# A change to a kernel

A Trainium2 kernel in raw Bass. Each change is traced through the code before it is run; then its result is given, and at the end why.

## The inputs

From the reference program:

~~~python
D_MODEL = 1024
BATCH = 1
SEQ = 512
DEPTH = 1
HEAD_DIM = 64
A_HEADS = 8
A_KV = 2
A_GROUP = A_HEADS // A_KV
A_WINDOW = 128
B_HEADS = 8
B_KV = 2
B_GROUP = B_HEADS // B_KV
CMP_LEN = 32
CMP_STRIDE = 16
CMP_HIDDEN = 256
SLC_LEN = 64
SLC_TOPK = 16
B_WINDOW = 512
Q_BLOCK = 128
REL_BUCKETS = 32
REL_MAX_EXACT = 16
REL_MAX_DIST = 128
PEER_HEADS = 8
PEER_KEYS = 128
PEER_EXPERTS = PEER_KEYS * PEER_KEYS
PEER_QDIM = 256
PEER_HALF = PEER_QDIM // 2
PEER_TOPK = 16
PEER_CHUNK = 128
PLE_DIM = 256
EPS = 1e-6
A_QW = A_HEADS * HEAD_DIM
A_KVW = A_KV * HEAD_DIM
B_QW = B_HEADS * HEAD_DIM
B_KVW = B_KV * HEAD_DIM
IN_SPLIT_SIZES = (A_QW, A_KVW, A_KVW, B_QW, B_KVW, B_KVW, B_KVW, B_KVW, B_KVW, B_KVW, 3 * B_HEADS, 2 * D_MODEL)
IN_COLS = sum(IN_SPLIT_SIZES)
kernel_name = "hybrid_swa_nsa_peer_block"
_drawn_inputs = setup_inputs
def setup_inputs(seed: int = 0) -> dict:
    key = jax.random.key(seed)
    ks = jax.random.split(key, 32)
    f32 = jnp.float32
    def nrm(k, shape, scale):
        return jax.random.normal(k, shape, f32) * scale
    L, D = DEPTH, D_MODEL
    return {
        'x': nrm(ks[0], (BATCH, SEQ, D), 1.0),
        'p': nrm(ks[1], (DEPTH, BATCH, SEQ, PLE_DIM), 1.0),
        'g_mix': 1.0 + nrm(ks[2], (L, D), 0.05),
        'w_in': nrm(ks[3], (L, D, IN_COLS), D ** -0.5),
        'a_sink': nrm(ks[4], (L, A_KV, A_GROUP), 0.5),
        'rel_bias': nrm(ks[5], (REL_BUCKETS, A_HEADS + B_HEADS), 0.5),
        'cmp_pos': nrm(ks[6], (L, CMP_LEN, HEAD_DIM), 0.1),
        'cmp_k_w1': nrm(ks[7], (L, CMP_LEN * HEAD_DIM, CMP_HIDDEN), (CMP_LEN * HEAD_DIM) ** -0.5),
        'cmp_k_w2': nrm(ks[8], (L, CMP_HIDDEN, HEAD_DIM), CMP_HIDDEN ** -0.5),
        'cmp_v_w1': nrm(ks[9], (L, CMP_LEN * HEAD_DIM, CMP_HIDDEN), (CMP_LEN * HEAD_DIM) ** -0.5),
        'cmp_v_w2': nrm(ks[10], (L, CMP_HIDDEN, HEAD_DIM), CMP_HIDDEN ** -0.5),
        'w_up_a': nrm(ks[11], (L, A_QW, D), A_QW ** -0.5),
        'w_up_b': nrm(ks[12], (L, B_QW, D), B_QW ** -0.5),
        'w_o': nrm(ks[13], (L, D, D), D ** -0.5),
        'g_ffn': 1.0 + nrm(ks[14], (L, D), 0.05),
        'peer_wq': nrm(ks[15], (L, D, PEER_HEADS * PEER_QDIM), D ** -0.5),
        'peer_k1': nrm(ks[16], (L, PEER_KEYS, PEER_HALF), PEER_HALF ** -0.5),
        'peer_k2': nrm(ks[17], (L, PEER_KEYS, PEER_HALF), PEER_HALF ** -0.5),
        'peer_u': nrm(ks[18], (L, PEER_EXPERTS, D), D ** -0.5),
        'peer_v': nrm(ks[19], (L, PEER_EXPERTS, D), 0.5),
        'g_ple': 1.0 + nrm(ks[20], (L, D), 0.05),
        'w_ple_gate': nrm(ks[21], (L, D, D), D ** -0.5),
        'w_ple': nrm(ks[22], (L, PLE_DIM, D), PLE_DIM ** -0.5),
        'g_final': 1.0 + nrm(ks[23], (D,), 0.05),
    }
def setup_inputs(seed=0):
    import zlib
    import numpy as np
    out = dict(_drawn_inputs(seed))
    spreads = {}
    factors = {'a_sink': 6.374, 'g_ple': 6.548}
    for name, (base, spread) in spreads.items():
        noise = np.random.default_rng([zlib.crc32(name.encode()), seed]).standard_normal(out[name].shape)
        drawn = base * np.exp(spread * noise) if base else spread * noise
        out[name] = __import__('jax').numpy.asarray(drawn.astype(out[name].dtype))
    for name, factor in factors.items():
        out[name] = (out[name] * factor).astype(out[name].dtype)
    return out
~~~

## The kernel

This version passes the check below. Parts that the changes do not touch are left out, as marked.

~~~python
import math
from contextlib import ExitStack
import numpy as np
import concourse.bass as bass
from concourse import mybir
D = 1024
S = 512
P = 128
TILES = S // P
KC = D // P
HALF = 512
DH = 64
HEADS = 8
GROUPS = 2
REP = HEADS // GROUPS
BUCKETS, MAX_EXACT, MAX_DIST = 32, 16, 128
CMP_LEN, CMP_STRIDE, CMP_HID = 32, 16, 256
NCMP = S // CMP_STRIDE - CMP_LEN // CMP_STRIDE + 1
LPAIR = CMP_LEN // 2
PK = 128
PH = 8
# ... lines 22 to 25 left out
NEG = -1e30
SCALE = DH ** -0.5
RUNS = [(0, 1, 16), (1, 1, 8), (2, 1, 5), (3, 1, 4), (4, 1, 3), (5, 3, 2), (8, 8, 1)]
NCAND = sum(na * nb for _, na, nb in RUNS)
LOW_RUNS = [(0, 1, 0, 8), (1, 1, 0, 4), (2, 2, 0, 2), (4, 4, 0, 1)]
HIGH_RUNS = [(0, 1, 8, 16), (1, 1, 4, 8), (2, 1, 2, 5), (3, 1, 2, 4), (4, 1, 1, 3), (5, 3, 1, 2), (8, 8, 0, 1)]
NLOW = sum(na * (b1 - b0) for _, na, b0, b1 in LOW_RUNS)
ROW_LEN = [nb for _, na, nb in RUNS for _ in range(na)]
ROW_START = [sum(ROW_LEN[:r]) for r in range(TK)]
PICK_ORDER = [h * TK + k for h0, h1, k0 in ((0, 4, 0), (4, 8, 0), (0, 8, 8)) for h in range(h0, h1)
              for k in range(k0, k0 + 8)]
# ... lines 37 to 45 stand in the diff
B_WQ0 = B_UP1 + KC
B_WO1 = B_WQ0 + 2 * PH
B_WQ1 = B_WO1 + KC
NBLK = B_WQ1 + 2 * PH
NPACK = B_UP1 + 2 * PH
RING = 5
SLOTS = 8
NG = 2
DT = (TILES - NG) * P
CHUNKS = PK
# ... lines 56 to 63 left out
HT = 2 * P
# ... lines 65 to 78 left out
def build(nc, a, out):
    f32, i32, u32 = mybir.dt.float32, mybir.dt.int32, mybir.dt.uint32
    ALU, ACT, AX = mybir.AluOpType, mybir.ActivationFunctionType, mybir.AxisListType
    V, T, A, G = nc.vector, nc.tensor, nc.scalar, nc.gpsimd
    ctx = ExitStack()
    with ctx:
        def sb(name, shape, dt=f32):
            return ctx.enter_context(nc.sbuf_tensor(name, shape, dt))
        def sem(name):
            return ctx.enter_context(nc.semaphore(name))
# ... lines 89 to 94 left out
        w2 = small[:, 56:312].rearrange("p (v h d) -> p v h d", v=2, h=2)
# ... lines 96 to 98 left out
        stat = sb("stat", [P, 64])
        dots = sb("dots", [P, NG, COLS])
        wts = sb("wts", [P, NG, COLS])
        relb = sb("relb", [BUCKETS + 1, 2 * HEADS])
        epsc = sb("epsc", [P, 1])
# ... lines 104 to 107 left out
        def place(start, shape, dt=None):
            n = int(np.prod(shape))
            assert start + n <= ARENA, (start, shape)
            v = ar[:, start:start + n]
            if dt is not None:
                v = v.bitcast(dt)
            if len(shape) == 2:
                v = v.rearrange("p (a b) -> p a b", a=shape[0])
            if len(shape) == 3:
                v = v.rearrange("p (a b c) -> p a b c", a=shape[0], b=shape[1])
            return v, start + n
        XS, ODD, SRG = 40960, 45056, 46080
        H2 = 32768
        SL = H2 + 2 * D
        xs, _ = place(XS, [TILES, D])
        ring, _ = place(ODD, [RING, D])
        odd, _ = place(ODD, [D])
        stream, end = place(SRG, [SRING, D])
        assert end == ARENA
        early, _ = place(SL, [TILES, D])
# ... lines 128 to 136 left out
        hT, at = place(at, [KC, S])
# ... lines 138 to 143 left out
        rbias, _ = place(at, [S + P])
        sw, at = place(at, [3, REP, S])
        pts, at = place(at, [4, S])
        gT, at = place(at, [2, 2, GROUPS * NCMP])
        kcT, at = place(at, [NCMP])
        vcs, at = place(at, [GROUPS, DH])
# ... lines 150 to 156 left out
        cm, cme = place(at, [2, LPAIR, GROUPS * NCMP])
        gz, at = place(at, [2, KC, 2 * HT])
        assert cme <= SL and at <= XS
        mixed, _ = place(0, [CHUNKS, DT])
        h2T0, _ = place(0, [KC, HT])
        s12_0, _ = place(2048, [2 * PH, PK])
        s12_1, _ = place(4096, [2 * PH, PK])
        qT, _ = place(8192, [2 * PH, HT])
        scr_0, _ = place(12288, [D])
        gffn, _ = place(13312, [D])
        mT, _ = place(64 * DT, [KC, S])
# ... lines 168 to 199 left out
        assert ra == 120 * DT
        pickT, _ = place(ODD, [4, DT])
        hot1, ha = place(XS, [2, WGRP, P])
        hot2, ha = place(ha, [2, WGRP, P])
        assert ha == XS + NG * D
        wpg, ta = place(0, [KC, D])
        wple, ta = place(ta, [2, D])
        pT, ta = place(ta, [2, S])
        gfin, ta = place(ta, [D])
        tT, ta = place(ta, [2, KC, P])
# ... lines 210 to 216 stand in the diff
        dot_rows = [psum[:, 2 * t:2 * t + 2, :].rearrange("p a b -> p (a b)") for t in range(NG)]
        def chunk_scores(c):
            return ps[6 + c % 2][:, 0:DT]
# ... lines 220 to 225 left out
        rdram = nc.dram_tensor("bias_rows", (2 * HEADS, S + P), f32, kind="Internal").ap()
        xdram = nc.dram_tensor("late_rows", (TILES, P, D), f32, kind="Internal").ap()
        x_loaded = [sem(f"x_loaded{t}") for t in range(TILES)]
        consts_loaded = sem("consts_loaded")
        rel_loaded = sem("rel_loaded")
        mask_row_set = sem("mask_row_set")
        block_loaded = [sem(f"block_loaded{i}") for i in range(RING)]
        wo_block_used = sem("wo_block_used")
        pool_consts_set = sem("pool_consts_set")
# ... lines 235 to 240 stand in the diff
        windows_ready = sem("windows_ready")
        bias_rows_ready = sem("bias_rows_ready")
        bias_rows_out = sem("bias_rows_out")
        bias_rows_stored = sem("bias_rows_stored")
        bias_tiles_loaded = sem("bias_tiles_loaded")
        cmp_hidden_ready = sem("cmp_hidden_ready")
        cmp_gelu_ready = sem("cmp_gelu_ready")
        cmp_made = sem("cmp_made")
        cmp_out = sem("cmp_out")
        scores_ready = sem("scores_ready")
# ... lines 251 to 312 left out
        BATCH = [(n, rh, br) for n in range(TILES) for rh in range(PAIR) for br in range(4)]
        SWA, SLC, WIN, CMP = range(4)
# ... lines 315 to 324 left out
            return q // 2 + 1, (q + 1) // 2
        def stream_used(i):
            return (dense_scores, i + 1) if i < CHUNKS else (values_made, i - CHUNKS + 1)
# ... lines 328 to 337 stand in the diff
                return up_made, b - B_UP0 + 1
            if b < B_UP1:
                return (wo_block_used, b - B_WO0 + 1) if b < B_UP1 - 1 else (wo_ready, 4)
# ... lines 341 to 347 left out
        def packed(b):
# ... lines 349 to 352 left out
            if b < B_WO1:
                return B_UP1 + b - B_WQ0
            if b < B_WQ1:
# ... lines 356 to 361 stand in the diff
        TURN_BANK = (2, 6, 2, 6)
        EMBED = (0, 4, 0, 4)
        block = ctx.enter_context(nc.Block())
        @block.sync
        def _(sp):
            for t in range(TILES):
                sp.dma_start(xs[:, t, :], a["x"][t * P:(t + 1) * P, :]).then_inc(x_loaded[t], 16)
            sp.dma_start(small[:, :], a["small"]).then_inc(consts_loaded, 16)
            sp.dma_start(relb[0:BUCKETS, :], a["rel_bias"]).then_inc(rel_loaded, 16)
            sp.dma_start(hot[:, :], a["hot"]).then_inc(rel_loaded, 16)
            for b in range(NBLK):
# ... lines 373 to 379 stand in the diff
                    for h in range(2 * HEADS):
                        w = 2 * P if h < HEADS else S
                        dst = biasA[:, h, :] if h < HEADS else biasB[:, h - HEADS, :]
                        src = bass.AP(tensor=rdram.tensor, offset=h * (S + P), ap=[[1, P], [1, w]])
                        sp.dma_start(dst, src).then_inc(bias_tiles_loaded, 16)
                if b == B_UP0:
                    sp.wait_ge(heads_out, PAIR * TILES)
                    sp.dma_start(gffn, a["g_ffn"]).then_inc(consts_loaded, 16)
                if b == B_WQ1 + RING - 1:
                    sp.wait_ge(wo_added, 2 * TILES)
                    for t in range(TILES):
                        sp.dma_start(xdram[t, :, :], xs[:, t, :]).then_inc(rows_stashed, 16)
            for i in range(2 * CHUNKS):
                if i < SRING:
                    sp.wait_ge(*used_up(NBLK - 1 - (NBLK - 2 - i) % RING))
# ... lines 395 to 398 left out
                if i == CHUNKS + SRING - 1:
                    sp.wait_ge(mix_made, WG)
                    for t in range(NG):
                        sp.dma_start(xs[:, t, :], xdram[t, :, :]).then_inc(rows_back, 16)
# ... lines 403 to 416 left out
            for t in range(NG, TILES):
                sp.dma_start(xs[:, t, :], xdram[t, :, :]).then_inc(rows_back, 16)
            for o, t in enumerate(ORDER):
                sp.wait_ge(tile_done, o + 1)
                sp.dma_start(out[t * P:(t + 1) * P, :], xs[:, t, :]).then_inc(out_stored, 16)
            sp.wait_ge(out_stored, 16 * TILES)
        @block.gpsimd
        def _(pool):
            G.memset(epsc[:, :], EPS).then_inc(pool_consts_set, 1)
# ... lines 426 to 432 left out
            G.affine_select(out=cmask, in_=cmask, compare_op=ALU.is_ge, fill=NEG, base=-(CMP_LEN - 1),
                            pattern=[[P, TILES], [-CMP_STRIDE, NCMP]], channel_multiplier=1).then_inc(pool_consts_set, 1)
# ... lines 435 to 441 left out
            def gather(n):
# ... lines 443 to 451 left out
                if n == SLOTS - 2:
                    pool.wait_ge(rows_stashed, 16 * TILES)
                    pool.wait_ge(rows_normed, 2 * TILES)
# ... lines 455 to 464 left out
        def _(act):
            nac = [0]
            def after(ins):
                nac[0] += 1
                ins.then_inc(act_step, 1)
                act.wait_ge(act_step, nac[0])
# ... lines 471 to 480 stand in the diff
                A.activation(hT[:, k, :], ps[k][:, :], ACT.Copy, scale=gmix[:, k:k + 1]).then_inc(hT_ready, 1)
            for j in range(11):
# ... lines 483 to 491 stand in the diff
            act.wait_ge(proj_out, 11 + TILES)
# ... lines 493 to 498 stand in the diff
                for q in range(PAIRS[i], PAIRS[i + 1]):
                    if q % 2 == 0:
                        act.wait_ge(probs_turned, q + 1)
                        if q >= 4:
                            act.wait_ge(values_added, q - 3)
                        A.activation(pts[0:rowsn, q % 4, :], ps[5 + q % 2][0:rowsn, :], ACT.Copy).then_inc(turned_out_act, 1)
            for i in range(len(BATCH) + 2):
                if i >= 2:
                    pt_evac(i - 2)
                if i < len(BATCH):
                    n, rh, br = BATCH[i]
                    w = NCMP if br == CMP else P * len(key_tiles(n, br))
                    act.wait_ge(max_ready, i + 1)
                    if br == SWA:
                        A.activation(esk[:, i, :], esk[:, i, :], ACT.Exp)
                    for r in range(REP):
                        last = A.activation(sw[:, i % 3, r, 0:w], sw[:, i % 3, r, 0:w], ACT.Exp,
                                            bias=nm[:, i, r:r + 1], accum_out=den[:, i, r:r + 1])
# ... lines 517 to 523 left out
            for h in range(2):
                for m in range(0, KC, 2):
                    A.activation(gz[:, h, m:m + 2, :], gz[:, h, m:m + 2, :], ACT.Sigmoid).then_inc(gate_sig, 1)
            def peer_norm(t0, t1):
# ... lines 528 to 530 left out
                A.activation(stat[:, 12 + t0:12 + t1], stat[:, 8 + t0:8 + t1], ACT.Sqrt, scale=1.0 / D,
                             bias=epsc[:, :]).then_inc(rms_ready, 1)
            def turned_evac(h2T, h):
                for b in range(4):
                    act.wait_ge(rows_turned, KC + 4 * h + b + 1)
                    A.activation(h2T[:, 2 * b:2 * b + 2, :], ps[4 * h + b].rearrange("p (a b) -> p a b", a=2),
                                 ACT.Copy).then_inc(hT_ready, 1)
# ... lines 538 to 553 left out
            def gate_exp(t):
                act.wait_ge(gate_args_ready, t + 1)
                A.activation(gdif[:, t, :], gdif[:, t, :], ACT.Exp).then_inc(gate_exps_ready, 1)
            def tail_norm(o):
                t = ORDER[o]
                act.wait_ge(sum_out, o + 1)
                A.activation(tjunk, xs[:, t, :], ACT.Square, accum_out=stat[:, 16 + t:17 + t]).then_inc(tail_rms, 1)
                act.wait_ge(tail_rms, 2 * o + 1)
                A.activation(stat[:, 32 + t:33 + t], stat[:, 16 + t:17 + t], ACT.Sqrt, scale=1.0 / D, bias=epsc[:, :]).then_inc(tail_rms, 1)
            def tail_gate(o):
                t = ORDER[o]
                act.wait_ge(tail_rrms, o + 1)
                for c in range(2):
                    act.wait_ge(tail_gate_made, 2 * o + c + 1)
                    A.activation(tsig[:, o % 2, c * HALF:(c + 1) * HALF], ps[TURN_BANK[o] + c], ACT.Sigmoid,
                                 scale=stat[:, 36 + t:37 + t]).then_inc(tail_gate_ready, 1)
            def tail_last_norm(o):
                t = ORDER[o]
                act.wait_ge(tail_added, o + 1)
                A.activation(tjunk, xs[:, t, :], ACT.Square, accum_out=stat[:, 20 + t:21 + t]).then_inc(final_rms, 1)
                act.wait_ge(final_rms, 2 * o + 1)
                A.activation(stat[:, 40 + t:41 + t], stat[:, 20 + t:21 + t], ACT.Sqrt, scale=1.0 / D, bias=epsc[:, :]).then_inc(final_rms, 1)
# ... lines 576 to 583 left out
            def gelu_dots(t):
                act.wait_ge(row_used, COLS * (t + 1))
                A.activation(dots[:, t, :], dots[:, t, :], ACT.Gelu_apprx_tanh).then_inc(gelu_ready, 1)
# ... lines 587 to 603 left out
            def part_hots(g):
                if g >= 2:
                    act.wait_ge(mix_made, g - 1)
                for j in range(WGRP):
                    tok = WGRP * g + j
                    last = A.activation(hot2[:, g % 2, j, :], iota[:, :], ACT.Abs, scale=-1.0,
                                        bias=pickT[:, 1, tok:tok + 1])
                last.then_inc(hot2_apart, 1)
            def gate_hots(g):
                act.wait_ge(hot2_apart, g + 1)
                for j in range(WGRP):
                    tok = WGRP * g + j
                    last = A.activation(hot2[:, g % 2, j, :], hot2[:, g % 2, j, :], ACT.Relu,
                                        scale=pickT[:, 3, tok:tok + 1], bias=pickT[:, 2, tok:tok + 1])
                last.then_inc(hot2_gated, 1)
            for c in range(CHUNKS):
                if c == 8:
                    act.wait_ge(experts_known, 3)
                if c == TURN_AT:
                    act.wait_ge(picks_turned, 2)
                    A.activation(pickT[:, 0:2, :], ps[4].rearrange("p (a b) -> p a b", a=2), ACT.Copy).then_inc(picks_out, 1)
                    A.activation(pickT[:, 2, :], ps[5][:, 0:DT], ACT.Copy).then_inc(picks_out, 1)
                    A.activation(pickT[:, 3, :], ps[5][:, 0:DT], ACT.Copy, scale=-1.0).then_inc(picks_out, 1)
# ... lines 627 to 630 left out
                if 0 <= g + 1 < WG:
                    if g == -1:
                        act.wait_ge(rows_stashed, 16 * TILES)
# ... lines 634 to 658 left out
        def _(dve):
            ndv = [0]
            def after(ins):
                ndv[0] += 1
# ... lines 663 to 668 stand in the diff
            V.memset(rbias[0:HEADS, 2 * P - 1:S + P], NEG).then_inc(bias_rows_out, 1)
            dve.wait_ge(pool_consts_set, 6)
            off = 0
            for a0, na, b0, b1 in LOW_RUNS + HIGH_RUNS:
                for x in range(na):
# ... lines 674 to 683 stand in the diff
                for g in range(GROUPS):
                    src = ps[j % 8][g * DH:(g + 1) * DH, :]
                    for par in range(2):
                        v = bass.AP(tensor=src.tensor, offset=src.offset + par,
                                    ap=[list(src.ap[0]), [2, LPAIR], [CMP_STRIDE, NCMP]])
# ... lines 689 to 699 stand in the diff
                return v.rearrange("p (g r) -> p g r", g=GROUPS)[:, :, 2 * rh:2 * rh + 2]
            def scores(i):
                n, rh, br = BATCH[i]
                if i >= 3:
                    dve.wait_ge(probs_turned, PAIRS[i - 2])
                if br == CMP:
                    dve.wait_ge(scores_ready, 4 * i + 4)
                    src = psum[:, 0:2, 0:2 * NCMP].rearrange("p g (r c) -> p g r c", r=2)
                    mask = cmask[:, n, :].unsqueeze(1).unsqueeze(1).broadcast_to([P, 2, 2, NCMP])
                    dst = sw[:, i % 3, :, 0:NCMP].rearrange("p (g r) c -> p g r c", g=2)
                    V.tensor_tensor(dst, src, mask, ALU.add).then_inc(scores_biased, 4)
                    dve.wait_ge(scores_biased, 4 * i + 4)
                    after(V.tensor_reduce(mx[:, i, :], sw[:, i % 3, :, 0:NCMP], AX.X, ALU.max))
                    V.tensor_scalar(nm[:, i, :], mx[:, i, :], NEG / 10, -1.0, ALU.max, ALU.mult).then_inc(max_ready, 1)
                    return
                w = P * len(key_tiles(n, br))
                for j in range(4):
# ... lines 717 to 719 left out
                    bias = (biasA if br == SWA else biasB)[:, h, w - 1::-1]
                    dve.wait_ge(scores_ready, 4 * i + j + 1)
                    V.tensor_tensor_reduce(out=sw[:, i % 3, u, 0:w], in0=ps[j][:, 0:w], in1=bias,
                                           scale=1.0, scalar=sink[:, h:h + 1] if br == SWA else NEG,
                                           op0=ALU.add, op1=ALU.max, accum_out=mx[:, i, u:u + 1]).then_inc(scores_biased, 1)
                dve.wait_ge(scores_biased, 4 * i + 4)
                ins = V.tensor_scalar(nm[:, i, :], mx[:, i, :], -1.0, None, ALU.mult)
                if br == SWA:
                    after(ins)
                    ins = V.tensor_tensor(by_group(esk[:, i, :]), heads_of(sink, rh), by_group(nm[:, i, :]), ALU.add)
                ins.then_inc(max_ready, 1)
            def row_scales(i):
# ... lines 732 to 736 left out
                if br == SWA:
                    V.reciprocal(scl[:, i, :], den[:, i, :]).then_inc(scale_ready, 1)
# ... lines 739 to 741 left out
                V.tensor_tensor(by_group(scl[:, i, :]), by_group(rcp[:, i, :]),
                                heads_of(gsig[:, n, k * HEADS:(k + 1) * HEADS], rh), ALU.mult).then_inc(scale_ready, 1)
# ... lines 744 to 758 left out
            dve.wait_ge(bias_tiles_loaded, 16 * 2 * HEADS)
            dve.wait_ge(pool_consts_set, 6)
            dve.wait_ge(proj_out, 11 + TILES + 1)
            for i in range(len(BATCH) + 2):
                if 1 <= i <= len(BATCH):
                    row_scales(i - 1)
                if i >= 2:
                    first_two = min(PAIRS[i - 2] + 2, PAIRS[i - 1])
# ... lines 767 to 772 stand in the diff
            def merge(h, m):
                i = KC * h + m
                dve.wait_ge(gate_sig, 4 * h + m // 2 + 1)
                dve.wait_ge(up_made, i + 1)
                after(V.tensor_tensor(gz[:, h, m, :], gz[:, h, m, :], ps[4 + m % 4], ALU.mult))
                V.tensor_tensor(mT[:, m, h * HT:(h + 1) * HT], gz[:, h, m, 0:HT], gz[:, h, m, HT:2 * HT],
                                ALU.add).then_inc(merged, 1)
            def add_mixer(t):
                for c in range(2):
                    dve.wait_ge(wo_ready, 2 * t + c + 1)
# ... lines 783 to 789 stand in the diff
                                           ALU.mult, ALU.mult).then_inc(rows_normed, 1)
            for m in range(KC):
                merge(0, m)
# ... lines 793 to 865 left out
            def split(t):
# ... lines 867 to 870 left out
                V.scalar_tensor_tensor(i2, i1, -float(PK), e, ALU.mult, ALU.add).then_inc(split_ready, 1)
# ... lines 872 to 884 left out
            def tail_scale(o):
                t = ORDER[o]
                dve.wait_ge(tail_rms, 2 * o + 2)
                V.reciprocal(stat[:, 36 + t:37 + t], stat[:, 32 + t:33 + t]).then_inc(tail_rrms, 1)
            def tail_turned(o):
                for c in range(2):
                    dve.wait_ge(tail_turned_pe, 2 * o + c + 1)
                    V.tensor_tensor(tT[:, o % 2, 4 * c:4 * c + 4, :], ps[TURN_BANK[o] + c].rearrange("p (a b) -> p a b", a=4),
                                    gple[:, 4 * c:4 * c + 4].unsqueeze(2).broadcast_to([P, 4, P]), ALU.mult).then_inc(tail_lhs_ready, 1)
            def tail_add(o):
# ... lines 895 to 901 left out
                V.tensor_tensor(xs[:, t, :], xs[:, t, :], tsig[:, o % 2, :], ALU.add).then_inc(tail_added, 1)
            def tail_out(o):
# ... lines 904 to 906 left out
                V.scalar_tensor_tensor(xs[:, t, :], xs[:, t, :], stat[:, 44 + t:45 + t], gfin,
                                       ALU.mult, ALU.mult).then_inc(tile_done, 1)
            def add_dense(t):
                if t == NG:
                    dve.wait_ge(rows_back, 16 * TILES)
# ... lines 912 to 934 left out
            def dot(t, k):
# ... lines 936 to 938 left out
                V.tensor_tensor_reduce(out=row_slot(n), in0=dot_rows[t], in1=row_slot(n),
                                       scale=1.0, scalar=0.0, op0=ALU.mult, op1=ALU.add,
                                       accum_out=dots[:, t, col:col + 1]).then_inc(row_used, 1)
            def weigh(t):
                dve.wait_ge(gelu_ready, t + 1)
                V.tensor_tensor(wts[:, t, :], dots[:, t, :], gate[:, t * COLS:(t + 1) * COLS],
                                ALU.mult).then_inc(weights_ready, 1)
                dve.wait_ge(weights_ready, t + 1)
            early_sum = psum[:, 0:2, :].rearrange("p a b -> p (a b)")
            def sum_early(k):
# ... lines 949 to 952 left out
                if k == 0:
                    V.tensor_scalar(early_sum, row_slot(n), w, None, ALU.mult).then_inc(row_used, 1)
                    return
                V.scalar_tensor_tensor(early_sum, row_slot(n), w, early_sum, ALU.mult, ALU.add).then_inc(row_used, 1)
            def accumulate(t, k):
# ... lines 958 to 962 left out
                if k == k0 + 1:
                    V.tensor_scalar(odd, row, w, None, ALU.mult).then_inc(row_used, 1)
# ... lines 965 to 967 left out
                V.scalar_tensor_tensor(to, row, w, to, ALU.mult, ALU.add).then_inc(row_used, 1)
            def close(t):
# ... lines 970 to 973 left out
                V.tensor_tensor(xs[:, t, :], xs[:, t, :], odd, ALU.add).then_inc(sum_out, 1)
            def apply_mix(g):
# ... lines 976 to 979 left out
                V.tensor_tensor(at, at, mix_bank(g).rearrange("p (j c) -> p c j", j=WGRP)[:, 0:c0, :],
                                ALU.mult).then_inc(mix_applied, 1)
            def apply_late(c):
# ... lines 983 to 987 left out
                V.tensor_tensor(mixed[:, c, 0:late], mixed[:, c, 0:late], late_gelu[:, c % LATE, 0:late],
                                ALU.mult).then_inc(late_applied, 1)
# ... lines 990 to 1041 left out
            dve.wait_ge(rows_stashed, 16 * TILES)
# ... lines 1043 to 1089 left out
        @block.tensor
        def _(pe):
            def arrive(b):
# ... lines 1093 to 1147 stand in the diff
                w = P * len(kts)
                for rr in range(2):
                    r = 2 * rh + rr
# ... lines 1151 to 1153 left out
                    for g in range(GROUPS):
                        half = slice(g * DH, (g + 1) * DH)
                        q = qk[half, r if br == SWA else 5 + r, n * P:(n + 1) * P]
                        if br == CMP:
                            T.matmul(ps[g][:, rr * NCMP:(rr + 1) * NCMP], q, kcT[half, :],
                                     start=True, stop=True).then_inc(scores_ready, 1)
                        else:
                            k = qk[half, {SWA: 4, SLC: 9, WIN: 10}[br], kts[0] * P:kts[0] * P + w]
                            T.matmul(ps[2 * rr + g][:, 0:w], q, k, start=True, stop=True).then_inc(scores_ready, 1)
            def weigh_values(i):
# ... lines 1164 to 1176 left out
                def apply(x):
# ... lines 1178 to 1180 left out
                    for g in range(GROUPS):
# ... lines 1182 to 1187 left out
                        last = T.matmul(ps[7][g * DH:(g + 1) * DH, side:side + HT], val,
# ... lines 1189 to 1194 left out
                if i + 2 < len(BATCH):
                    queries_keys(i + 2)
                    for part in range(4):
                        gate_part(i + 2, part)
                if br == SWA and i:
                    pe.wait_ge(heads_out, i // 4)
                for x in range(len(kts)):
# ... lines 1202 to 1209 stand in the diff
                    arrive(B_MG + m)
                    if m:
                        pe.wait_ge(gate_out, m)
                last = T.matmul(ps[4], blk(B_MG + m)[:, k * P:(k + 1) * P], hT[:, k, :],
# ... lines 1214 to 1223 stand in the diff
                for m in range(KC):
                    i = KC * h + m
                    b = (B_UP1 if h else B_UP0) + m
                    arrive(b)
                    if i >= 4:
                        pe.wait_ge(merged, i - 3)
                    for j in range(2):
                        for c in range(4):
                            last = T.matmul(ps[4 + m % 4][:, j * HT:(j + 1) * HT],
                                            blk(b)[:, (4 * j + c) * P:(4 * j + c + 1) * P],
# ... lines 1234 to 1248 left out
            def turn(h):
                pe.wait_ge(rows_normed, TILES + 2 * h + 2)
                for b in range(4):
# ... lines 1252 to 1256 left out
                    last.then_inc(rows_turned, 1)
# ... lines 1258 to 1266 left out
            def queries(h, h2T):
                pe.wait_ge(hT_ready, KC + 4 * h + 4)
# ... lines 1269 to 1283 left out
            pe.wait_ge(heads_out, PAIR * TILES)
# ... lines 1285 to 1395 left out
OUT_SHAPE = (1, S, D)
def lay_out(i):
# ... lines 1398 to 1400 left out
    def by_chunk(w, cols):
        return w[:, cols].reshape(KC, P, len(cols)).transpose(1, 0, 2).reshape(P, -1)
    q_a, k_a, v_a, q_b = 0, 512, 640, 768
    k_c, v_c, k_s, v_s, k_w, v_w, b_g, m_g = 1280, 1408, 1536, 1664, 1792, 1920, 2048, 2072
    pair = lambda base, r: np.concatenate([ar(DH) + base + r * DH, ar(DH) + base + (r + REP) * DH])
    run = lambda base: ar(P) + base
    zcols = [pair(q_a, r) for r in range(REP)] + [run(k_a)] + [pair(q_b, r) for r in range(REP)]
    zcols += [run(k_s), run(k_w), run(k_c), run(v_c)]
    blocks = [by_chunk(w_in, c) for c in zcols]
# ... lines 1410 to 1419 stand in the diff
    up = up.reshape(2, GROUPS, REP, DH, D).transpose(0, 2, 1, 3, 4).reshape(2 * HEADS * DH, D)
    blocks += [by_chunk(up, run(m * P)) for m in range(KC)]
    blocks += [f["w_o"][0][k * P:(k + 1) * P] for k in range(KC)]
    blocks += [by_chunk(f["peer_wq"][0], run(j * P)) for j in range(2 * PH)]
    assert len(blocks) == NPACK
    pos = f["cmp_pos"][0].T
    w2 = np.stack([f["cmp_k_w2"][0].reshape(2, P, DH), f["cmp_v_w2"][0].reshape(2, P, DH)])
    small = np.concatenate([
        f["g_mix"][0].reshape(KC, P).T, f["g_ple"][0].reshape(KC, P).T, np.concatenate([pos, pos]),
        np.broadcast_to(f["a_sink"][0].reshape(1, HEADS), (P, HEADS)),
        w2.transpose(2, 0, 1, 3).reshape(P, -1),
        f["peer_k1"][0].T, f["peer_k2"][0].T], axis=1)
# ... lines 1432 to 1461 left out
~~~

## The check

Each version is built for the chip and then run in the instruction-level simulator with its race detector on. The run must end, and the outputs must be finite and agree with the reference within bounds. A version can fail by a data race, a semaphore race, a deadlock, NaN or inf, wrong values, a read of memory that it has not written, or a refusal by the build. The simulator fills memory that was never written with NaN and refuses most reads of bytes that still belong to an earlier tile.

## Change 1, to the kernel above

~~~diff
--- before.py
+++ after.py
@@ -37,9 +37,9 @@
 ZT = 13
 NAT_COLS = 3 * 128 + 24
 NATB = 4
-B_W1 = ZT
-B_NAT = B_W1 + 8
-B_MG = B_NAT + NATB
+B_NAT = ZT
+B_W1 = B_NAT + NATB
+B_MG = B_W1 + 8
 B_UP0 = B_MG + 2 * KC
 B_WO0 = B_UP0 + KC
 B_UP1 = B_WO0 + KC
@@ -210,7 +210,8 @@
         tsig, ta = place(ta, [2, D])
         tjunk, ta = place(ta, [D])
         assert ta <= 68 * DT
-        hot, _ = place(0, [S + P])
+        hot, hot_end = place(cme, [S + P])
+        assert hot_end <= SL
         hot = hot[0:BUCKETS + 1, :]
         psum = ctx.enter_context(nc.psum_tensor("psum", [P, 8, HALF], f32))
         ps = [psum[:, i, :] for i in range(8)]
@@ -235,6 +236,9 @@
         rms_ready = sem("rms_ready")
         rows_normed = sem("rows_normed")
         rows_turned = sem("rows_turned")
+        squares_ready = sem("squares_ready")
+        nat_block_used = sem("nat_block_used")
+        cmp_block_used = sem("cmp_block_used")
         hT_ready = sem("hT_ready")
         proj_ready = sem("proj_ready")
         proj_out = sem("proj_out")
@@ -328,10 +332,11 @@
         def used_up(b):
             if b < ZT:
                 return proj_ready, b + 1
-            if b < B_NAT:
-                return cmp_hidden_ready, 2 * ((b - B_W1) // 4) + 2
+            if b < B_W1:
+                return (nat_block_used, b - B_NAT + 1) if b < B_W1 - 1 else (proj_ready, ZT + TILES)
             if b < B_MG:
-                return proj_ready, ZT + TILES
+                kv, part = divmod(b - B_W1, 4)
+                return (cmp_block_used, 3 * kv + part + 1) if part < 3 else (cmp_hidden_ready, kv + 1)
             if b < B_UP0:
                 return gate_made, b - B_MG + 1
             if b < B_WO0:
@@ -356,6 +361,8 @@
                 return B_WO0 + b - B_WO1
             return B_UP1 + b - B_WQ1
         VALUE_BANK = (6, 4)
+        def hidden(kv, hb):
+            return ps[((1, 2), (7, 5))[kv][hb]][:, 0:GROUPS * NCMP]
         TAIL_W = 20
         FIRST_TAIL = 76
         ORDER = (0, 2, 3, 1)
@@ -373,7 +380,7 @@
                 if b >= RING:
                     sp.wait_ge(*used_up(b - RING))
                 sp.dma_start(ring[:, b % RING, :], a["wpack"][packed(b), :, :]).then_inc(block_loaded[b % RING], 16)
-                if b == 0:
+                if b == RING - 1:
                     sp.wait_ge(bias_rows_out, 1)
                     sp.dma_start(rdram, rbias[0:2 * HEADS, :]).then_inc(bias_rows_stored, 16)
                     sp.wait_ge(bias_rows_stored, 16)
@@ -471,10 +478,19 @@
             act.wait_ge(pool_consts_set, 1)
             def norm_rows(t, col, sq):
                 after(A.activation(sq[t], xs[:, t, :], ACT.Square, accum_out=stat[:, col + t:col + t + 1]))
-            for t in range(TILES):
+            def first_root(t):
+                A.activation(stat[:, 4 + t:5 + t], stat[:, t:t + 1], ACT.Sqrt, scale=1.0 / D,
+                             bias=epsc[:, :]).then_inc(rms_ready, 1)
+            A.activation(stat[:, 63:64], epsc[:, :], ACT.Sqrt)
+            for t in (0, 2):
                 act.wait_ge(x_loaded[t], 16)
                 norm_rows(t, 0, [early[:, i, :] for i in range(TILES)])
-            A.activation(stat[:, 4:8], stat[:, 0:4], ACT.Sqrt, scale=1.0 / D, bias=epsc[:, :]).then_inc(rms_ready, 1)
+                if t == 2:
+                    act.wait_ge(squares_ready, 1)
+                    first_root(1)
+                first_root(t)
+            act.wait_ge(squares_ready, 2)
+            first_root(3)
             act.wait_ge(consts_loaded, 16)
             for k in range(KC):
                 act.wait_ge(rows_turned, k + 1)
@@ -483,9 +499,6 @@
                 act.wait_ge(proj_ready, j + 1)
                 q = j < 4 or 5 <= j < 9
                 A.activation(qk[:, j, :], ps[j % 8], ACT.Copy, scale=SCALE if q else 1.0).then_inc(proj_out, 1)
-            for j in range(4):
-                act.wait_ge(cmp_hidden_ready, j + 1)
-                A.activation(gT[:, j // 2, j % 2, :], ps[1 + j][:, 0:GROUPS * NCMP], ACT.Gelu_apprx_tanh).then_inc(cmp_gelu_ready, 1)
             for t in range(TILES):
                 act.wait_ge(proj_ready, ZT + t + 1)
                 A.activation(vn[:, t, :], ps[(ZT + t) % 8][:, 0:NAT_COLS], ACT.Copy).then_inc(proj_out, 1)
@@ -493,6 +506,11 @@
             for t in range(TILES):
                 last = A.activation(gsig[:, t, :], vn[:, t, 384:408], ACT.Sigmoid)
             last.then_inc(proj_out, 1)
+            for kv in range(2):
+                act.wait_ge(cmp_hidden_ready, kv + 1)
+                for hb in range(2):
+                    last = A.activation(gT[:, kv, hb, :], hidden(kv, hb), ACT.Gelu_apprx_tanh)
+                last.then_inc(cmp_gelu_ready, 1)
             def pt_evac(i):
                 n, rh, br = BATCH[i]
                 rowsn = NCMP if br == CMP else P
@@ -663,6 +681,19 @@
                 ins.then_inc(dve_step, 1)
                 dve.wait_ge(dve_step, ndv[0])
             V.memset(relb[BUCKETS:BUCKETS + 1, :], NEG).then_inc(mask_row_set, 1)
+            def first_square(t):
+                dve.wait_ge(x_loaded[t], 16)
+                V.tensor_tensor_reduce(out=early[:, t, :], in0=xs[:, t, :], in1=xs[:, t, :], scale=1.0, scalar=0.0,
+                                       op0=ALU.mult, op1=ALU.add, accum_out=stat[:, t:t + 1]).then_inc(squares_ready, 1)
+            def first_norm(t):
+                dve.wait_ge(rms_ready, t + 1)
+                after(V.reciprocal(stat[:, 24 + t:25 + t], stat[:, 4 + t:5 + t]))
+                V.tensor_scalar(early[:, t, :], xs[:, t, :], stat[:, 24 + t:25 + t], None, ALU.mult).then_inc(rows_normed, 1)
+            first_square(1)
+            first_norm(0)
+            first_square(3)
+            for t in range(1, TILES):
+                first_norm(t)
             dve.wait_ge(bias_rows_ready, 1)
             V.tensor_copy(rbias[0:2 * HEADS, 0:HALF], ps[6][0:2 * HEADS, :])
             after(V.tensor_copy(rbias[0:2 * HEADS, HALF:S + P], ps[7][0:2 * HEADS, 0:P]))
@@ -674,10 +705,6 @@
                     start = ROW_START[a0 + x]
                     V.tensor_copy(candno[:, off:off + b1 - b0], iota[:, start + b0:start + b1])
                     off += b1 - b0
-            dve.wait_ge(rms_ready, 1)
-            after(V.reciprocal(stat[:, 24:28], stat[:, 4:8]))
-            for t in range(TILES):
-                V.tensor_scalar(early[:, t, :], xs[:, t, :], stat[:, 24 + t:25 + t], None, ALU.mult).then_inc(rows_normed, 1)
             for kv in range(2):
                 j = 11 + kv
                 dve.wait_ge(proj_ready, j + 1)
@@ -689,11 +716,12 @@
                         pos = posT[g * DH:(g + 1) * DH, par:CMP_LEN:2].unsqueeze(2).broadcast_to([DH, LPAIR, NCMP])
                         V.tensor_tensor(cm[par * DH:(par + 1) * DH, kv, :, g * NCMP:(g + 1) * NCMP], v, pos,
                                         ALU.add).then_inc(windows_ready, 1)
-            dve.wait_ge(cmp_made, 1)
-            for g in range(GROUPS):
-                V.tensor_copy(kcT[g * DH:(g + 1) * DH, :], ps[3][0:DH, g * NCMP:(g + 1) * NCMP])
-                last = V.tensor_copy(vcs[0:NCMP, g, :], ps[4][0:NCMP, g * DH:(g + 1) * DH])
-            last.then_inc(cmp_out, 1)
+            def compressed_out():
+                dve.wait_ge(cmp_made, 1)
+                for g in range(GROUPS):
+                    V.tensor_copy(kcT[g * DH:(g + 1) * DH, :], ps[5][0:DH, g * NCMP:(g + 1) * NCMP])
+                    last = V.tensor_copy(vcs[0:NCMP, g, :], ps[6][0:NCMP, g * DH:(g + 1) * DH])
+                last.then_inc(cmp_out, 1)
             def by_group(v):
                 return v.rearrange("p (g r) -> p g r", g=GROUPS)
             def heads_of(v, rh):
@@ -767,6 +795,8 @@
                     pt_evac(i - 2, PAIRS[i - 2], first_two)
                 if i < len(BATCH):
                     scores(i)
+                if i == 1:
+                    compressed_out()
                 if i >= 2:
                     pt_evac(i - 2, first_two, PAIRS[i - 1])
                     heads_evac(i - 2)
@@ -783,7 +813,7 @@
                     V.tensor_tensor(xs[:, t, c * HALF:(c + 1) * HALF], xs[:, t, c * HALF:(c + 1) * HALF],
                                     ps[2 * (t % 2) + c][:, :], ALU.add).then_inc(wo_added, 1)
             def peer_norm(t0, t1):
-                dve.wait_ge(rms_ready, 2 + (t0 > 0))
+                dve.wait_ge(rms_ready, TILES + 1 + (t0 > 0))
                 after(V.reciprocal(stat[:, 28 + t0:28 + t1], stat[:, 12 + t0:12 + t1]))
                 for t in range(t0, t1):
                     V.scalar_tensor_tensor(hn[t], xs[:, t, :], stat[:, 28 + t:29 + t], gffn,
@@ -1093,55 +1123,70 @@
                 pe.wait_ge(block_loaded[b % RING], 16 * (b // RING + 1))
             def blk(b):
                 return ring[:, b % RING, :]
-            pe.wait_ge(rel_loaded, 32)
             pe.wait_ge(pool_consts_set, 6)
-            pe.wait_ge(mask_row_set, 1)
-            T.matmul(ps[6][0:2 * HEADS, :], relb[:, :], hot[:, 0:HALF], start=True, stop=True)
-            T.matmul(ps[7][0:2 * HEADS, 0:P], relb[:, :], hot[:, HALF:S + P], start=True, stop=True).then_inc(bias_rows_ready, 1)
-            pe.wait_ge(bias_rows_out, 1)
-            pe.wait_ge(rows_normed, TILES)
-            for k in range(KC):
-                for t in range(TILES):
+            for t in range(TILES):
+                pe.wait_ge(rows_normed, t + 1)
+                for k in range(KC):
                     last = T.transpose(ps[k][:, t * P:(t + 1) * P], early[:, t, k * P:(k + 1) * P], ident[:, :])
-                last.then_inc(rows_turned, 1)
-            pe.wait_ge(hT_ready, KC)
+                    if t == TILES - 1:
+                        last.then_inc(rows_turned, 1)
             for j in range(ZT):
                 arrive(j)
+                if j == 6:
+                    pe.wait_ge(bias_rows_out, 1)
                 if j >= 8:
                     pe.wait_ge(proj_out, j - 7)
                 for k in range(KC):
+                    if j == 0:
+                        pe.wait_ge(hT_ready, k + 1)
                     last = T.matmul(ps[j % 8], blk(j)[:, k * P:(k + 1) * P], hT[:, k, :],
                                     start=(k == 0), stop=(k == KC - 1))
                 last.then_inc(proj_ready, 1)
+                if j == 0:
+                    pe.wait_ge(rel_loaded, 32)
+                    pe.wait_ge(mask_row_set, 1)
+                    T.matmul(ps[6][0:2 * HEADS, :], relb[:, :], hot[:, 0:HALF], start=True, stop=True)
+                    T.matmul(ps[7][0:2 * HEADS, 0:P], relb[:, :], hot[:, HALF:S + P], start=True,
+                             stop=True).then_inc(bias_rows_ready, 1)
+            pe.wait_ge(proj_out, ZT + TILES - 8)
+            for k in range(KC):
+                if k % 2 == 0:
+                    arrive(B_NAT + k // 2)
+                w = blk(B_NAT + k // 2)[:, (k % 2) * HALF:(k % 2) * HALF + NAT_COLS]
+                for t in range(TILES):
+                    last = T.matmul(ps[(ZT + t) % 8][:, 0:NAT_COLS], hT[:, k, t * P:(t + 1) * P], w,
+                                    start=(k == 0), stop=(k == KC - 1))
+                    if k == KC - 1:
+                        last.then_inc(proj_ready, 1)
+                if k % 2 and k < KC - 1:
+                    last.then_inc(nat_block_used, 1)
             for kv in range(2):
                 pe.wait_ge(windows_ready, 4 * kv + 4)
                 if kv == 0:
                     pe.wait_ge(proj_out, 11)
-                for b in range(4):
-                    arrive(B_W1 + 4 * kv + b)
+                else:
+                    pe.wait_ge(proj_out, 11 + TILES)
+                for l in range(LPAIR):
+                    b = B_W1 + 4 * kv + l // 4
+                    if l % 4 == 0:
+                        arrive(b)
+                    for hb in range(2):
+                        w = blk(b)[:, (l % 4) * CMP_HID + hb * P:(l % 4) * CMP_HID + (hb + 1) * P]
+                        last = T.matmul(hidden(kv, hb), w, cm[:, kv, l, :],
+                                        start=(l == 0), stop=(l == LPAIR - 1))
+                    if l == LPAIR - 1:
+                        last.then_inc(cmp_hidden_ready, 1)
+                    elif l % 4 == 3:
+                        last.then_inc(cmp_block_used, 1)
+            def compress():
+                pe.wait_ge(cmp_gelu_ready, 2)
                 for hb in range(2):
-                    for l in range(LPAIR):
-                        w = blk(B_W1 + 4 * kv + l // 4)[:, (l % 4) * CMP_HID + hb * P:(l % 4) * CMP_HID + (hb + 1) * P]
-                        last = T.matmul(ps[1 + 2 * kv + hb][:, 0:GROUPS * NCMP], w, cm[:, kv, l, :],
-                                        start=(l == 0), stop=(l == LPAIR - 1))
-                    last.then_inc(cmp_hidden_ready, 1)
-            for b in range(NATB):
-                arrive(B_NAT + b)
-            for t in range(TILES):
-                j = ZT + t
-                for k in range(KC):
-                    w = blk(B_NAT + k // 2)[:, (k % 2) * HALF:(k % 2) * HALF + NAT_COLS]
-                    last = T.matmul(ps[j % 8][:, 0:NAT_COLS], hT[:, k, t * P:(t + 1) * P], w,
-                                    start=(k == 0), stop=(k == KC - 1))
-                last.then_inc(proj_ready, 1)
-            pe.wait_ge(cmp_gelu_ready, 4)
-            for hb in range(2):
-                T.matmul(ps[3][0:DH, 0:GROUPS * NCMP], w2[:, 0, hb, :], gT[:, 0, hb, :], start=(hb == 0), stop=(hb == 1))
-            for g in range(GROUPS):
-                for hb in range(2):
-                    last = T.matmul(ps[4][0:NCMP, g * DH:(g + 1) * DH], gT[:, 1, hb, g * NCMP:(g + 1) * NCMP],
-                                    w2[:, 1, hb, :], start=(hb == 0), stop=(hb == 1))
-            last.then_inc(cmp_made, 1)
+                    T.matmul(ps[5][0:DH, 0:GROUPS * NCMP], w2[:, 0, hb, :], gT[:, 0, hb, :], start=(hb == 0), stop=(hb == 1))
+                for g in range(GROUPS):
+                    for hb in range(2):
+                        last = T.matmul(ps[6][0:NCMP, g * DH:(g + 1) * DH], gT[:, 1, hb, g * NCMP:(g + 1) * NCMP],
+                                        w2[:, 1, hb, :], start=(hb == 0), stop=(hb == 1))
+                last.then_inc(cmp_made, 1)
             def queries_keys(i):
                 n, rh, br = BATCH[i]
                 kts = key_tiles(n, br)
@@ -1202,8 +1247,6 @@
                     if x and x + 1 < len(kts):
                         turn(x + 1)
                     apply(x)
-            pe.wait_ge(cmp_out, 1)
-            pe.wait_ge(proj_out, 11 + TILES)
             def gate_part(i, part):
                 m, k = i // 2, 4 * (i % 2) + part
                 if k == 0:
@@ -1214,10 +1257,13 @@
                                 start=(k == 0), stop=(k == KC - 1))
                 if k == KC - 1:
                     last.then_inc(gate_made, 1)
+            pe.wait_ge(cmp_gelu_ready, 1)
             for i in range(2):
                 queries_keys(i)
                 for part in range(4):
                     gate_part(i, part)
+            compress()
+            pe.wait_ge(cmp_out, 1)
             for i in range(len(BATCH)):
                 weigh_values(i)
             def up(h):
@@ -1410,10 +1456,10 @@
     nat = np.concatenate([run(v_a), run(v_s), run(v_w), ar(3 * HEADS) + b_g])
     wn = np.zeros((P, KC, HALF), np.float32)
     wn[:, :, :NAT_COLS] = by_chunk(w_in, nat).reshape(P, KC, NAT_COLS)
+    blocks += [wn[:, 2 * b:2 * b + 2].reshape(P, D) for b in range(NATB)]
     for w in ("cmp_k_w1", "cmp_v_w1"):
         w1 = f[w][0].reshape(LPAIR, P, CMP_HID)
         blocks += [w1[4 * b:4 * b + 4].transpose(1, 0, 2).reshape(P, D) for b in range(4)]
-    blocks += [wn[:, 2 * b:2 * b + 2].reshape(P, D) for b in range(NATB)]
     for m in range(KC):
         blocks += [by_chunk(w_in, run(m_g + m * P)), by_chunk(w_in, run(m_g + D + m * P))]
     up = np.concatenate([f["w_up_a"][0], f["w_up_b"][0]])
~~~

### Trace

1. Hunks in order:
 - Block order: `B_NAT`=13, `B_W1`=17, `B_MG`=25 (unchanged).
 - `hot` moves to `place(cme, ...)`, with a new assert.
 - New semaphores `squares_ready`, `nat_block_used`, `cmp_block_used`.
 - `used_up` gets new cases for blocks 13 to 24.
 - `hidden(kv, hb)` maps to banks (1,2) and (7,5).
 - SP stores the bias rows at `b == RING - 1`.
 - ACT: a dummy Sqrt into `stat` column 63, squares of tiles 0 and 2, one root per tile; the gelus move after the gate sigmoid.
 - DVE: `first_square`, `first_norm`, `compressed_out`; `peer_norm` threshold raised.
 - PE: transposes by tile, bias rows after j=0, NAT before the hidden layer, `compress()` after two query batches.
 - `lay_out` swaps the NAT and w1 blocks.

2. Packing. `lay_out` appends NATB=4 NAT blocks after the 13 zcols, then 4+4 w1 blocks. Loader indices 13–16 and 17–24 match. `packed(b)` is partly left out, but `B_UP0` and later constants do not move.

3. First norm. ACT squares tile 0 (waiting through `after`), then `first_root(0)` makes `rms_ready` 1. After tile 2's square it waits for `squares_ready` 1; `first_root(1)` makes 2 and `first_root(2)` makes 3. After `squares_ready` 2, `first_root(3)` makes 4. DVE runs square 1, norm 0 (wait 1), square 3, then norms 1, 2, 3 (waits 2, 3, 4). Can this cycle? Square 1 needs only x. Norm 0 needs ACT's tile 0, and ACT's tile 0 needs nothing from DVE. Square 3 then runs and ACT can pass. No cycle.

4. Does DVE read `xs[:, 0, :]` without a wait on `x_loaded[0]`? The order runs through `rms_ready`, whose producer follows ACT's own x wait and completed square. The overwrite of `early[:, 0, :]` is ordered the same way. For tile 1, `rms_ready` 2 follows `squares_ready` 1, so DVE's square has completed before its second write. The dummy Sqrt reads `epsc` after `pool_consts_set` 1, and no printed line reads column 63.

5. Later counts. Four roots now precede the FFN norm. `peer_norm` waits for 5 and 6, matching 4+1 and 4+2. `rows_normed` still gains four first, so `TILES + 2 * h + 2` holds. `rows_turned` gains eight, only at t=3.

6. Transposes. For t=0..3, PE waits for `rows_normed` t+1 and writes column t of every bank. At t=3, k=0 the increment releases bank 0 to ACT. Could PE collide there? PE next writes banks 1..7, and returns to bank 0 at j=0, k=0 behind `hT_ready` 1. The transposes do not accumulate, so interleaving the banks is harmless.

7. Bias rows. By the end of j=0 PE has waited for `hT_ready` 8, so banks 6 and 7 are drained. The two matmuls write them, DVE copies them after norm 3, and j=6 waits for `bias_rows_out` 1; j=7 follows. Deadlock? SP has issued blocks 0..4 before waiting for `bias_rows_out`; j=0 needs only block 0, and `relb` and `hot` were issued earlier. Block 5 comes after the bias tiles, and its `used_up(0)` is `proj_ready` 1. Closed.

8. `hot` at its new address. SP fills it before the PE read (`rel_loaded` 32). `cm` ends at `cme`, so it does not overlap. `gz` does overlap, but its data comes from gate matmuls that PE issues much later, each signalled by `gate_made`. `early` begins at SL, and `hot_end <= SL` is asserted. Does the assert hold? Several placements are left out. `gz` takes 8192 words and ends by 40960, so `at` is at most 32768 and `cme` at most 34752, while SL is 34816; 640 words fit only if `at` is at most 32192. The printed lines do not decide it; this remains a build risk.

9. Projections j=8..12 wait for `proj_out` 1..5, as before. NAT uses banks 5, 6, 7, 0 and waits for 9, meaning evacuations j=0..8 are done; the last users were j=5, 6, 7, 8. The four accumulations use four separate banks, so one `start` cannot clear another's bits, by the zero region that the Trainium skill's PSUM page describes.

10. NAT ring use. `nat_block_used` rises at k=1, 3, 5 to 3; `used_up` asks 1, 2, 3 for blocks 13..15 and `proj_ready` 17 for block 16. The fourth increment at k=7 is t=3, after all reads. Block 18 loads after `nat_block_used` 1 into slot 3, where block 13 lay. Consistent.

11. Hidden layer. kv=0 waits for `windows_ready` 4 and `proj_out` 11; banks 1 and 2 last held j=9 and j=10 (`proj_out` 10 and 11). kv=1 waits for 15, so NAT banks 5 and 7 are evacuated. `cmp_block_used` rises at l=3, 7, 11 to 3 per kv; `used_up` asks `3 * kv + part + 1`, and the last part asks `cmp_hidden_ready` kv+1. The two hb groups lie in separate banks.

12. ACT waits: the NAT evacuation needs `proj_ready` 14..17, all produced without gelu. The gelus then wait for `cmp_hidden_ready` 1 and 2 and raise `cmp_gelu_ready` to 2. PE's kv=1 wait for `proj_out` 15 depends only on ACT work before the gelus. No cycle.

13. Score banks. `queries_keys(0)` writes banks 0..3: bank 0 (NAT t=3) is freed by `proj_out` 15; 1 and 2 by `cmp_gelu_ready` 1; 3 by `windows_ready` 4. `gate_part` writes bank 4, freed by `windows_ready` 8. All are awaited on PE.

14. `compress()` writes bank 5 (gelu input of kv=1) after `cmp_gelu_ready` 2, and bank 6 after NAT t=1's evacuation. DVE reads 5 and 6, and PE waits for `cmp_out` 1 before `weigh_values(0)`, which turns into 5 and sums in 7; 6 is first turned into by `weigh_values(1)`. `kcT` and `vcs` first serve batch 3 (CMP); `queries_keys(3)` is issued from `weigh_values(1)`, later.

15. Could the deferred copy deadlock? DVE at i=0 does scores(0); at i=1 `row_scales(0)` needs ACT's exponentials of batch 0, which need `max_ready` 1. Then scores(1) needs `queries_keys(1)`, issued before `compress`. `compressed_out` follows, and PE's wait is met. At i=2 DVE needs `weigh_values(0)`, now free. The waits on lines 1151–1153 are left out; scores(0) can satisfy any wait for its own banks.

16. `rbias` shares space with `sw`. SP waits for `bias_rows_stored` before the tile loads, and DVE waits for `bias_tiles_loaded` before scores. `posT` is covered through `proj_ready`, `hT_ready` and ACT's `consts_loaded`. The operands remain fp32, and both `tensor_tensor_reduce` inputs start on the same partition.

17. Weighing: no fault was found in counts, banks or order. The riskiest new access is `compress()` into banks 5 and 6 between query batches; `pe.wait_ge(cmp_gelu_ready, 2)` and `pe.wait_ge(cmp_out, 1)` close it. What is left is the unseen total behind `hot_end <= SL`. The forecast is a pass.

Verdict before the run: it passes the check (chance of passing: 90 in 100).

### Result

The version passed the check. It also gave the right result on a Trainium2 chip.

## Why change 1 passed

A near version failed with a data race:

~~~text
PsumBankConflict: PSUM bank conflict (core 0): PE WRITE(psum) and the earlier Activation READ(psum) both use PSUM bank 1, partitions 0-31, and nothing orders them: the earlier instruction is Activation instruction #35 and engine PE is only synchronized with Activation instructions through #30.
Prior Instruction I-3131 : ACT Activation wait:S[cmp_hidden_ready]>=1 out=[dt.float32@arena_set+29888:[[50176, 128], [1, 62]]] in=[dt.float32@psum_set+512:[[4096, 128], [1, 62]], 0, 1, 0] func=ActivationFunctionType.Gelu_apprx_tanh 
[cut]
~~~

From that version to this one:

~~~diff
--- before.py
+++ after.py
@@ -1258,4 +1258,5 @@
                 if k == KC - 1:
                     last.then_inc(gate_made, 1)
+            pe.wait_ge(cmp_gelu_ready, 1)
             for i in range(2):
                 queries_keys(i)
~~~

The easiest place to break is PSUM bank 1 where PE passes from the hidden layer to the first scores. `hidden(0, 0)` is `ps[1]`. ACT now reads it late: the kv=0 gelu stands after four `vn` evacuations and four gate sigmoids. `queries_keys(0)` writes `ps[2 * rr + g]`, so bank 1 comes at rr=0, g=1. The line `pe.wait_ge(cmp_gelu_ready, 1)`, standing before the query loop, keeps the two apart; the increment sits on the second gelu of kv=0, so it covers banks 1 and 2.

The near version lacks exactly that line. Its message names ACT #35, which waits for `cmp_hidden_ready` 1 and reads `psum_set+512` with 62 columns: bank 1, GROUPS*NCMP wide. PE was synchronized through #30. The printed ACT instructions give 1 dummy root, 2 squares, 4 roots, 8 `hT`, 11 projections and 4 `vn`: 30, the point of `proj_out` 15 awaited before kv=1. Four sigmoids follow, then the gelu, #35. The PE writer is cut off; likely it is the score matmul. Without the line, PE next meets a gelu wait in `compress()`, after two query batches.

The rule is the PSUM page's: two engines must not use one bank and quadrant at once, and program order on two engines orders nothing. The message applies it to partitions 0-31.

The trace in hindsight. The forecast was right. Step 13 decided it: it frees banks 1 and 2 "by `cmp_gelu_ready` 1", awaited on PE, the line whose absence failed the near version. Step 17 ranked `compress()` in banks 5 and 6 as riskiest; the near run shows the earlier wait guarding banks 1 and 2. Step 8 left `hot_end <= SL` open because placements are left out; the build settles it, since the assert held. Step 15 rested on a guess about the left-out lines in `queries_keys`; the run ended, so no deadlock arises there. Steps 2 and 16 also leaned on parts left out, the body of `packed(b)` and the definition of `posT`; the run, with right values and no race report, bears them out.

To carry over. When a PSUM evacuation is moved later on its engine, find the next matmul that writes each of its banks and check that PE is ordered behind that evacuation before it, for example by a wait, directly or through another engine that has waited, for that evacuation or for a later compute result of its engine, since a wait on an earlier ACT result does not cover it.
